# A change to a kernel

A Trainium2 kernel in Tile. Each change is traced through the code before it is run; then its result is given, and at the end why.

## The inputs

From the reference program:

~~~python
D_MODEL = 1024
BATCH = 1
SEQ = 256
DEPTH = 1
MEM_LEN = 256
NSA_HEADS = 8
NSA_GROUPS = 2
NSA_HPG = NSA_HEADS // NSA_GROUPS
NSA_DH = D_MODEL // 16
NSA_WIDTH = NSA_HEADS * NSA_DH
KV_WIDTH = NSA_GROUPS * NSA_DH
CMP_LEN = 32
CMP_STRIDE = 16
SEL_BLOCK = 64
SEL_TOP = 16
WINDOW = 512
NSA_QBLOCK = 64
CONV_WIDTH = D_MODEL // 2
CONV_K = 31
GLA_HEADS = 4
GLA_DK = D_MODEL // 16
GLA_DV = D_MODEL // 8
GLA_RANK = 16
GLA_TAU = 16.0
GLA_CHUNK = 64
REL_BUCKETS = 32
REL_MAX_DIST = 128
XA_HEADS = 4
XA_DH = D_MODEL // XA_HEADS
N_EXPERTS = 32
TOP_K = 4
D_EXPERT = D_MODEL
SWIGLU_ALPHA = 1.702
SWIGLU_LIMIT = 7.0
MOE_BLOCK = 128
N_BRANCH = 3
BRANCH_WIDTH = D_MODEL // 2
DEEPNORM_ALPHA = (2 * DEPTH) ** 0.25
DEEPNORM_BETA = (8 * DEPTH) ** -0.25
IN_SIZES = (NSA_WIDTH, 6 * KV_WIDTH, 3 * NSA_HEADS, 2 * CONV_WIDTH,
            GLA_HEADS * GLA_DK, GLA_HEADS * GLA_DK, GLA_HEADS * GLA_DV, GLA_RANK,
            GLA_HEADS * GLA_DV, N_BRANCH * D_MODEL)
~~~

The reference program's inputs, by name, type and shape:

~~~text
x: float32 [1, 256, 1024]
mem: float32 [1, 256, 1024]
rel_bias: float32 [32, 8]
w_in: float32 [1, 1024, 6952]
cmp_pe: float32 [1, 2, 32, 64]
cmp_w1: float32 [1, 2, 32, 64, 64]
cmp_b1: float32 [1, 2, 64]
cmp_w2: float32 [1, 2, 64, 64]
conv_w: float32 [1, 31, 512]
conv_b: float32 [1, 512]
conv_norm_g: float32 [1, 512]
conv_norm_b: float32 [1, 512]
gla_gate_w: float32 [1, 16, 256]
gla_gate_b: float32 [1, 256]
gla_norm_g: float32 [1, 128]
w_branch: float32 [1, 3, 512, 1024]
w_out: float32 [1, 1024, 1024]
xa_wq: float32 [1, 1024, 1024]
xa_wkv: float32 [1, 1024, 2048]
xa_wo: float32 [1, 1024, 1024]
router_w: float32 [1, 1024, 32]
router_b: float32 [1, 32]
expert_w_gu: float32 [1, 32, 1024, 2048]
expert_b_gu: float32 [1, 32, 2048]
expert_w_down: float32 [1, 32, 1024, 1024]
expert_b_down: float32 [1, 32, 1024]
norm_g: float32 [1, 3, 1024]
norm_b: float32 [1, 3, 1024]
~~~

## The kernel

This version passes the check below. Parts that the changes do not touch are left out, as marked.

~~~python
import math
from contextlib import ExitStack
import numpy as np
import concourse.bass as bass
import concourse.tile as tile
from concourse import mybir
import concourse._compat as _compat
def _warn_once_fixed(msg, *args, **kwargs):
    kwargs.pop("level", None)
_compat.warn_once_per_call_stack = _warn_once_fixed
_compat.log.warn_once_per_call_stack = _warn_once_fixed
try:
    bass.log.warn_once_per_call_stack = _warn_once_fixed
except Exception:
    pass
F32 = mybir.dt.float32
F32R = mybir.dt.float32r
I32 = mybir.dt.int32
U32 = mybir.dt.uint32
AF = mybir.ActivationFunctionType
ALU = mybir.AluOpType
AX = mybir.AxisListType
ENG = mybir.EngineType
PSUM = bass.MemoryType.PSUM
DRAM = bass.MemoryType.DRAM
P = 128
S = 256
D = 1024
E = 32
CAP = 64
ALPHA = 2.0 ** 0.25
NEG = -1.0e30
TAPS = 31
NCMP = 15
R0 = 6
PRIO = 3000
# ... lines 37 to 43 stand in the diff
    def __init__(self, tiles):
        self.tiles = tiles
    def __getitem__(self, key):
        _, t, s = key
        return self.tiles[t, s.start // 512][:, s.start % 512:s.start % 512 + s.stop - s.start]
HALVES = slice(0, 512), slice(512, 1024)
class Front:
    def __init__(self, tc, I):
        self.tc, self.nc, self.I = tc, tc.nc, I
        self.after, self.ahead, self.quick, self.pooled = [], [], 1, 0
    def copy(self, out, in_, scale=1.0):
        self.nc.scalar.activation(out, in_, AF.Copy, scale=scale)
    def split(self, h, l, src, scale=None):
        self.copy(h, src, scale=scale or 1.0)
        if scale:
            self.nc.vector.scalar_tensor_tensor(l, src, scale, h.bitcast(F32), op0=ALU.mult, op1=ALU.subtract)
        else:
            self.nc.vector.tensor_sub(l, src, h.bitcast(F32))
    def transpose(self, out, in_):
        k = in_.shape[0]
        self.nc.tensor.transpose(out, in_, self.ident[0:k, 0:k])
    def bank(self):
        return self.ps_s.tile([P, 512], F32, name="s")
    def gate(self, out, in_, scale=1.0):
        return self.nc.scalar.activation(out, in_, AF.Tanh, scale=scale / 2)
    def gated(self, out, gate, in_):
        self.nc.vector.scalar_tensor_tensor(out, gate, 1.0, in_, op0=ALU.add, op1=ALU.mult)
    def fetch(self, w, r0, c0, n, heads=False, parts=1):
        t = self.ring.tile([P, 4, 512], F32, name="w")
        at = 0
        for a, m in c0 if isinstance(c0, tuple) else ((c0, n),):
            if heads:
                for g in range(2):
                    self.nc.sync.dma_start(t[64 * g:64 * g + 64, :, at:at + m],
                                           w[S * g:S * g + S, a:a + m].rearrange("(j p) c -> p j c", p=64))
            else:
                for j in range(0, 4, 4 // parts):
                    k = j + 4 // parts
                    self.nc.sync.dma_start(t[:, j:k, at:at + m],
                                           w[r0 + j * P:r0 + k * P, a:a + m].rearrange("(j p) c -> p j c", p=P))
            at += m
        return t
    def wslot(self, w, r0, c0, n, pair=False, into=None, heads=False):
        t = self.ahead.pop() if self.ahead else self.fetch(w, r0, c0, n, heads)
        h, l = into or (self.wsp.tile([P, 4, 512], F32R, name=name) for name in ("wh", "wl"))
        if self.after:
            self.copy(h[0:1, :, 0:1], self.after.pop().bitcast(F32))
        with self.tc.high_priority(offset=PRIO):
            if self.quick:
                self.quick -= 1
                for j in range(4):
                    self.split(h[:, j, :n], l[:, j, :n], t[:, j, :n])
            elif pair:
                for j in range(4):
                    hv, lv = (a[:, j, :].rearrange("p (i g d) -> p i g d", i=4, g=2) for a in (h, l))
                    self.split(hv, lv, t[:, j, :].rearrange("p (g i d) -> p i g d", g=2, i=4))
            else:
                for j, eng in ((0, self.nc.vector), (2, self.nc.gpsimd if self.pooled else self.nc.vector)):
                    js = slice(j, j + 2)
                    self.copy(h[:, js, :n], t[:, js, :n])
                    eng.tensor_tensor(out=l[:, js, :n], in0=t[:, js, :n], in1=h[:, js, :n].bitcast(F32), op=ALU.subtract)
        return h, l
    def project(self, w, c0, n, outs, x, nslots=2, pair=False, small=False, heads=False):
        nc = self.nc
        xh, xl = x
        nb = 1 + max(o[0] for o in outs)
        banks = []
        for b in range(nb):
            banks.append(self.bank() if small else self.ps_b.tile([P, 512], F32, name="big"))
        seen = set()
        for s in range(nslots):
            wh, wl = self.wslot(w, s * 512, c0, n, pair, heads=heads)
            for j in range(4):
                kt = s * 4 + j
                last = kt == nslots * 4 - 1
                for o in outs:
                    b, off = o[0], o[1]
                    if o[2] == 'T':
                        ops = ((o[3](wh, j), xh[:, kt, :]), (o[3](wh, j), xl[:, kt, :]), (o[3](wl, j), xh[:, kt, :]))
                        dst = banks[b][:, off:off + S]
# ... lines 124 to 129 left out
                    for i, (l, r) in enumerate(ops):
                        self.last = nc.tensor.matmul(dst, l, r, start=(b not in seen), stop=(last and i == 2), skip_group_check=True)
                        seen.add(b)
# ... lines 133 to 158 left out
    def consts(self, cst, keep):
        nc, I = self.nc, self.I
        self.ident = cst.tile([P, P], F32, name="ident")
        self.ones = keep.tile([P, P], F32, name="ones")
        nc.vector.memset(self.ones[:], 1.0)
        b = self.bank()
        for _ in range(8):
# ... lines 166 to 176 left out
    def norm(self, pool, r, out, gb):
# ... lines 178 to 185 left out
        for s in HALVES:
            nc.vector.scalar_tensor_tensor(out(s), r[:, s], mv[:, 0:1], gb[:, 0, s], op0=ALU.subtract, op1=ALU.mult)
        for s in HALVES:
            nc.vector.scalar_tensor_tensor(out(s), out(s), rs[:, 0:1], gb[:, 1, s], op0=ALU.mult, op1=ALU.add)
    def rel_table(self, pool):
        nc, I = self.nc, self.I
# ... lines 192 to 213 left out
        nc, I = self.nc, self.I
# ... lines 215 to 227 left out
    def conv_in(self, pool):
        nc, I = self.nc, self.I
# ... lines 230 to 233 left out
        gb = self.projT(w, GATE0, self.x)
        for i in range(2):
            first = self.gate(sg[:, 2 * i:2 * i + 2, :], gb[i][:].rearrange("p (m t) -> p m t", m=2))
# ... lines 237 to 240 left out
    def conv_out(self, pool):
# ... lines 242 to 245 left out
        def tap(m, k, v):
            scale, shift = cp[:, m, k:k + 1], cp[:, m, TAPS:TAPS + 1]
            eng = nc.gpsimd if m == 3 else nc.vector
            if k == 0:
                eng.tensor_scalar(y[:, m, :], u[:, m, 0:S], scale, shift, op0=ALU.mult, op1=ALU.add)
            elif m == 3:
                eng.tensor_scalar_mul(v, u[:, m, k:k + S], scale)
                eng.tensor_tensor(out=y[:, m, :], in0=y[:, m, :], in1=v, op=ALU.add)
            else:
                eng.scalar_tensor_tensor(y[:, m, :], u[:, m, k:k + S], scale, y[:, m, :], op0=ALU.mult, op1=ALU.add)
        def end():
# ... lines 257 to 286 left out
        return end
    def gla_in(self, keep, pool):
        nc, I = self.nc, self.I
# ... lines 290 to 309 left out
    def misc_in(self, keep, pool):
        nc, I = self.nc, self.I
# ... lines 312 to 322 left out
        for kt in range(8):
            for i, (l, r) in enumerate(((mh, xh), (mh, xl), (ml, xh))):
# ... lines 325 to 332 left out
        self.ng = keep.tile([P, 2, 8, 3], F32, name="ng")
        nc.vector.tensor_scalar(self.ng[:].rearrange("p t h b -> p t (h b)"), b[:, 0:48].rearrange("p (t c) -> p t c", t=2), 0.5, 0.5,
                                op0=ALU.mult, op1=ALU.add)
# ... lines 336 to 349 left out
        for m in range(2):
            for t in range(2):
                nc.vector.tensor_tensor_scan(self.gB[:, m, t, :], self.ones[:], z[:, m, t * P:t * P + P], 0.0,
                                             op0=ALU.mult, op1=ALU.add)
    def gla(self, pool, opool):
        nc, I = self.nc, self.I
        lm = pool.tile([P, 6, 64], I32, name="lm")
        nc.gpsimd.dma_start(lm[:], I['levels'])
        at = pool.tile([P, 2, 4, P], F32, name="gat")
# ... lines 359 to 447 left out
    def nsa_in(self, pool):
        nc, I = self.nc, self.I
# ... lines 450 to 491 left out
        nc.vector.tensor_scalar(t2[:], t2[:], 0.044715, 1.0, op0=ALU.mult, op1=ALU.add)
# ... lines 493 to 567 left out
        acc, before, pts = {}, [], []
# ... lines 569 to 585 left out
        nc, I = self.nc, self.I
# ... lines 587 to 603 left out
    def out_proj(self, w, o, enter=None, after={}, into=None):
# ... lines 605 to 607 left out
        def part(s, c, ws, t):
            ts = slice(t * P, t * P + P)
            wh, wl = ws
            for j in range(4):
                kt = s * 4 + j
                for i, (l, r) in enumerate(((oh, wh), (oh, wl), (ol, wh))):
# ... lines 614 to 628 left out
    def residual(self, res, bank, t, c):
        cs = slice(c * 512, c * 512 + 512)
        self.nc.vector.scalar_tensor_tensor(res[:, t, cs], res[:, t, cs], ALPHA, bank[:], op0=ALU.mult, op1=ALU.add)
    def mem_in(self, m):
        mem = self.ring.tile([P, 2, D], F32, name="w")
        self.nc.sync.dma_start(mem[:], self.I['mem'].rearrange("(t p) d -> p t d", p=P))
        self.to_T(mem, 8, into=m)
    def four(self, out, banks, **kw):
        for i, b in enumerate(banks):
# ... lines 638 to 640 left out
    def queries(self, xo, q):
        for c in range(2):
            self.four(q[:, 4 * c:4 * c + 4, :], self.projT(self.I['xa_wq'], c * 512, xo), scale=1.0 / 16)
    def values(self, m, v, c):
        b = self.projN(self.I['xa_wkv'], D + c * 512, m)
# ... lines 646 to 684 left out
    def mixed(self, xo, v, pt):
        nc = self.nc
        oh, ol = xo
# ... lines 688 to 694 left out
class Moe:
    def __init__(self, f):
        self.f, self.nc, self.tc, self.I = f, f.nc, f.tc, f.I
    def prepare(self, cst, pool):
        nc, I, f = self.nc, self.I, self.f
# ... lines 700 to 707 left out
        for i, v in enumerate((self.gw, rw)):
            nc.vector.tensor_reduce(tot[:, i, :], v[:].rearrange("p k e -> p e k"), axis=AX.X, op=ALU.add)
# ... lines 710 to 739 left out
    def route(self, cst, wk, w, o, into, enter, r, x2h, row):
        nc, f = self.nc, self.f
        self.x2h, self.x2l = x2h, Rows({})
        rT = wk.tile([P, 8, S], F32, name="rT")
        st = wk.tile([P, 2, 2, 6], F32, name="st")
        mv = wk.tile([P, 2, 4], F32, name="mv")
        rs, shift, minus = (lambda t: mv[:, t, 1:2]), (lambda t: mv[:, t, 2:3]), (lambda t: mv[:, t, 3:4])
        cols = lambda c: slice(c * 512, c * 512 + 512)
        def rows(t, c, bank):
            f.residual(r, bank, t, c)
            nc.vector.bn_stats(st[:, t, c, :], r[:, t, cols(c)])
            if c:
                nc.vector.bn_aggr(mv[:, t, 0:2], st[:, t])
                f.rpow(wk, rs(t), mv[:, t, 1:2], 1e-5, 1)
# ... lines 754 to 772 left out
        def busy():
            b = f.ps_b.tile([P, 512], F32, name="big")
            for _ in range(6):
                nc.tensor.matmul(b[:], self.onesr[:], o[0][:, 0:2, :].rearrange("p k t -> p (k t)"), start=True, stop=True)
        lg, m4 = self.lg, self.m4
        rep = wk.tile([P, 2, E + 4], F32, name="rep")
        m8 = wk.tile([P, 2, 8], F32, name="m8")
        nm = wk.tile([P, 2], F32, name="nm")
        self.G = G = cst.tile([P, 2, E], F32, name="G")
        base = wk.tile([P, 2, E], F32, name="base")
# ... lines 783 to 785 left out
        def largest(t):
            v = lg[:, t, 0:E]
            nc.vector.scalar_tensor_tensor(v, lb[t][:, 0:E], rs(t), base[:, t, :], op0=ALU.mult, op1=ALU.add)
# ... lines 789 to 797 left out
        def between(bank):
# ... lines 799 to 804 left out
        banks = f.out_proj(w, o, enter, {(0, 0): lambda b: rows(0, 0, b), (0, 1): first_rows, (1, 0): between}, into)
# ... lines 806 to 821 left out
        M = wk.tile([P, 2, E], F32R, name="M")
# ... lines 823 to 836 left out
        nc.vector.scalar_tensor_tensor(posm[:], b[:, 0:2 * E].rearrange("p (t e) -> p t e", t=2), 1.0, M, op0=ALU.add, op1=ALU.mult)
        busy()
        def gate():
            nc.vector.scalar_tensor_tensor(G[:], posm[:], 0.0, G[:], op0=ALU.is_gt, op1=ALU.mult)
            sm = cst.tile([P, 2], F32, name="sm")
            nc.vector.tensor_reduce(sm[:], G[:], axis=AX.X, op=ALU.add)
# ... lines 843 to 845 left out
    def residual(self, gb, x2):
        nc, f = self.nc, self.f
        for i in range(2):
            dg = self.tile("xno", [P, D])
            for k in range(8):
                nc.vector.tensor_scalar_mul(dg[:, k * P:k * P + P], f.ident[:], f.rowc[:, 3 + 8 * i + k:4 + 8 * i + k])
            for c in range(2):
                b, s = self.pm.tile([P, 512], F32, name="m"), slice(c * 512, c * 512 + 512)
                nc.tensor.matmul(b[:], f.one[:].to_broadcast([P, P]), dg[:, s], start=True, stop=True)
                f.copy(gb[:, i, s], b[:])
        for t in range(2):
            for s in HALVES:
                self.nc.gpsimd.tensor_tensor(out=x2[:, t, s], in0=self.x2h[:, t, s].bitcast(F32),
                                             in1=self.x2l[:, t, s].bitcast(F32), op=ALU.add)
            for i, op in enumerate((ALU.mult, ALU.add)):
                self.nc.gpsimd.tensor_tensor(out=x2[:, t, :], in0=x2[:, t, :], in1=gb[:, i, :], op=op)
    def last_rows(self, gb, rows):
        for i in range(2):
            for c in range(2):
                b, s = self.pm.tile([P, 512], F32, name="m"), slice(c * 512, c * 512 + 512)
                self.nc.tensor.matmul(b[:], self.f.ident[0:2, i:i + 1].to_broadcast([2, P]), rows[:, s], start=True, stop=True)
                self.f.copy(gb[:, i, s], b[:])
    def add(self, x2, t):
        for c in range(2):
            self.nc.tensor.matmul(self.y[t][c][:], self.ia[:], x2[:, t, c * 512:c * 512 + 512], start=False, stop=False,
                                  skip_group_check=True)
    def load(self, e, last=False):
        W = {}
        for k in range(8):
            w = self.ring_of()
            self.nc.sync.dma_start(w[:].rearrange("p a b -> p (a b)"), self.I['expert_w_gu'][e, k * P:k * P + P, :])
            W[k] = w[:].rearrange("p a b -> p (a b)")
        for k in (0, 2, 1, 3):
            w = self.ring_of()
            v = w[:].rearrange("p a b -> p (a b)")
            rows = lambda a, z: self.I['expert_w_down'][e, (2 * k + a) * P:(2 * k + z) * P, :].rearrange("(j p) d -> p j d", p=P)
            for a, z in ((0, 1), (1, 2)) if last and k == 3 else ((0, 2),):
                self.nc.sync.dma_start(v[:, a * D:z * D].rearrange("p (j d) -> p j d", j=z - a), rows(a, z))
            for i in range(2):
                W[8 + 2 * k + i] = v[:, i * D:i * D + D]
        return W
    def biases(self, pool):
        nc, I = self.nc, self.I
# ... lines 889 to 893 left out
    def setup(self, cst):
        nc, f, t = self.nc, self.f, self.bt
        self.bd = self.tile("xno", [P, D])
# ... lines 897 to 905 left out
    def tile(self, name, shape, dt=F32, bufs=1):
        return (self.own if name == "ye" else self.wk).tile(shape, dt, name=name, bufs=bufs)
# ... lines 908 to 910 left out
    def onehot(self, pe, parts):
        for t in range(2):
            for e, base, n, c in parts:
                self.nc.vector.tensor_scalar(pe[t][:, c:c + n], self.io[:, 0:n], float(base), self.posm[:, t, e:e + 1],
                                             op0=ALU.add, op1=ALU.is_equal)
        return pe
    def take(self, pe, xn, c):
        b = self.pm.tile([P, 512], F32, name="m")
        n, s = pe[0].shape[1], slice(c * 512, c * 512 + 512)
        for i, (x, t) in enumerate(((self.x2h, 0), (self.x2l, 0), (self.x2h, 1), (self.x2l, 1))):
# ... lines 921 to 930 left out
    def scaled(self, out, in_, d, on_dve):
        g, t = (self.f.rowc[:, i + d:i + d + 1] for i in (3, 11))
        if on_dve:
            self.nc.vector.tensor_scalar(out, in_, g, t, op0=ALU.mult, op1=ALU.add)
        else:
            self.nc.scalar.activation(out, in_, AF.Identity, scale=g, bias=t)
    def gather_T(self, pe, xT, xT1, j):
        b = self.pm.tile([P, 512], F32, name="m")
        for v in range(2):
            d = 2 * j + v
            for i, (x, t) in enumerate(((self.x2h, 0), (self.x2l, 0), (self.x2h, 1), (self.x2l, 1))):
# ... lines 942 to 951 left out
    def gates(self, pe, parts, tag="pg"):
        pg = self.wk.tile([P, 2, P], F32, name="pg", tag=tag)
# ... lines 954 to 957 left out
    def gates_T(self, pg, pgT):
        b = self.pm.tile([P, 512], F32, name="m")
        for t in range(2):
            self.f.transpose(b[:, t * P:t * P + P], pg[:, t, :])
        self.f.copy(pgT[:], b[:, 0:S].rearrange("p (t q) -> p t q", t=2))
        return pgT
    def gates_of(self, e, pe, w):
        return self.gates_T(self.gates(pe, [(e, 0, c, w) for c in range(0, P, w)], "xTo"), self.tile("pgTo", [P, 2, P]))
    def places(self, blocks):
        return [self.gu() if w == CAP else self.pm.tile([P, 512], F32, name="m") for _, w in blocks]
    def gu(self):
        return [self.pgu.tile([P, 512], F32, name=name) for name in "gu"]
    def up(self, e, W, blocks, gus, between=(), lag=0):
        nc = self.nc
        at = 4
        picks = self.wk.tile([P, 512], F32R, name="pick", tag="gc")
        pick = picks[:, 0:P]
        nc.vector.tensor_scalar_mul(pick, self.half[:], self.sel[:, e:e + 1])
        if blocks[-1][1] != CAP:
            for c in (P, P + 128):
                nc.vector.tensor_scalar_mul(picks[:, c:c + 64], self.half[:, 0:64], 0.0)
            nc.vector.tensor_copy(picks[:, P + 64:P + 128], pick[:, 32:96].bitcast(F32))
        def part(gu, xT, w, k):
            for c in range(4):
                h, j = c % 2, c // 2
                dst = gu[j][w * h:w * h + w, :] if w == CAP else gu[w * c:w * c + w, :]
                nc.tensor.matmul(dst, xT[:, k, :], W[k][:, c * 512:c * 512 + 512], start=(k == 0),
                                 stop=(k == 7 and at != 7), skip_group_check=True)
        def bias(gu, w):
            for j in range(2):
                if w == CAP:
                    nc.tensor.matmul(gu[j][:], pick, self.bg[:, j, :], start=False, stop=(at == 7), skip_group_check=True)
                else:
                    nc.tensor.matmul(gu[:], picks[:, P + 64 - 64 * j:2 * P + 64 - 64 * j], self.bg[:, j, :],
                                     start=False, stop=(at == 7 and j == 1), skip_group_check=True)
        for step in range(8 + lag):
            now = [(gu, xT, w, step - lag * i) for i, (gu, (xT, w)) in enumerate(zip(gus, blocks))]
            for gu, xT, w, k in now:
                if 0 <= k < 8:
                    part(gu, xT, w, k)
            for gu, xT, w, k in now:
                if k == at:
                    bias(gu, w)
            for when, fn in between:
                if when == step:
                    fn()
        return gus
    def act(self, gu, w, uc):
        nc = self.nc
        n = 2 * w
        g, u = gu if w == CAP else (gu[0:64, :], gu[64:128, :])
        gc = self.tile("gc", [P, 512])
        sg = self.row(4)
        hs = [slice(0, 256), slice(256, 512)]
        def clip_g(s):
            nc.vector.tensor_scalar_min(gc[0:n, s], g[:, s], 7.0)
            nc.scalar.activation(sg[0:n, s], gc[0:n, s], AF.Sigmoid, scale=1.702)
        def clip_u(s):
            nc.vector.tensor_scalar(uc[0:n, s], u[:, s], 7.0, -7.0, op0=ALU.min, op1=ALU.max)
        def prod(s):
            nc.vector.tensor_mul(gc[0:n, s], gc[0:n, s], sg[0:n, s])
            nc.vector.scalar_tensor_tensor(uc[0:n, s], uc[0:n, s], 1.0, gc[0:n, s], op0=ALU.add, op1=ALU.mult)
        clip_g(hs[0])
        clip_u(hs[0])
        clip_g(hs[1])
        prod(hs[0])
        clip_u(hs[1])
        prod(hs[1])
        return uc
    def pick(self, e):
        pk = self.wk.tile([P, 64], F32, name="pk")
        self.nc.vector.tensor_scalar_mul(pk[:], self.half[:, 32:96], self.sel[:, e:e + 1])
        return pk
    def rows_up(self, W, xT, gu, pk, between=()):
        nc = self.nc
        for k in range(8):
            for c in range(4):
                nc.tensor.matmul(gu[32 * c:32 * c + 32, :], xT[:, k, :], W[k][:, c * 512:c * 512 + 512], start=(k == 0),
                                 stop=(k == 7), skip_group_check=True)
            if k == 4:
                for j in range(2):
                    nc.tensor.matmul(gu[64 * j:64 * j + 64, :], pk[:], self.bg[:, j, :].bitcast(F32), start=False, stop=False,
                                     skip_group_check=True)
# ... lines 1041 to 1049 stand in the diff
        for c in range(2):
# ... lines 1051 to 1061 stand in the diff
            src = b[:, 2 * i * n:(2 * i + 2) * n].rearrange("p (j s) -> p j s", j=2)
            if i:
                nc.vector.tensor_copy(hT[:, 2 * i:2 * i + 2, 0:n], src)
            else:
                f.copy(hT[:, 2 * i:2 * i + 2, 0:n], src)
        return hT
    def down(self, W, blocks, between=()):
        ks = (0, 1, 4, 5, 2, 3, 6, 7)
        for i, k in enumerate(ks):
            h, j = k // 4, k % 4
            for hT, w, pd in blocks:
                for c in range(2):
                    p0 = 64 * c + (0 if w == CAP else 32 * (i % 2))
                    self.nc.tensor.matmul(pd[p0:p0 + w, :], hT[:, j, h * w:h * w + w], W[8 + k][:, c * 512:c * 512 + 512],
                                          start=(i < P // (2 * w)), stop=(i >= 8 - P // (2 * w)), skip_group_check=True)
            for at, fn in between:
                if at == i:
                    fn()
    def combine(self, pgT, ye, alone=False, last=False):
        for t in range(2):
            for c in range(2):
                rows, v = (slice(64 * c, 64 * c + 64), 0) if alone else (slice(0, P), c)
                self.nc.tensor.matmul(self.y[t][c][:], pgT[rows, t, :], ye[rows, v, :], start=False, stop=last,
                                      skip_group_check=True)
    def block_up(self, e, W, xT, w):
# ... lines 1087 to 1094 stand in the diff
        self.f.copy(ye[:, 0:512], pd[:])
        self.combine(pgT, ye[:].rearrange("p (c d) -> p c d", c=2), True)
    def run(self, out, split):
        nc, tc, f = self.nc, self.tc, self.f
        compute = [ENG.PE, ENG.Activation, ENG.DVE]
        order = [(i + FIRST) % E for i in range(E)]
        def slots_from(e):
            pe = self.halves("pe", P)
            parts = [(order[e + i], 0, CAP, i * CAP) for i in range(2)]
            gates = [(order[e + i], i * CAP, i * CAP, CAP) for i in range(2)]
            return self.onehot(pe, parts), gates
        def gates_all():
            b = self.pm.tile([P, 512], F32, name="m")
            for t in range(2):
                f.transpose(b[0:E, t * P:t * P + P], self.G[:, t, :])
            nc.vector.tensor_copy(GT, b[0:E, 0:S])
        def bias(t):
            for h in range(2):
                nc.tensor.matmul(self.y[t][h][:], GT[:, t * P:t * P + P], self.bd[0:E, h * 512:h * 512 + 512],
                                 start=False, stop=False, skip_group_check=True)
        def busy():
            b = self.pm.tile([P, 512], F32, name="m")
            for _ in range(8):
                nc.tensor.matmul(b[:], self.x2h[:, 0, 0:P], self.x2h[:, 0, 0:512], start=True, stop=True)
        GT = self.tile("pgTo", [P, 2, P])[0:E, 0:2, :].rearrange("e t p -> e (t p)")
        xT = self.wk.tile([P, 8, P], F32, name="xT0", tag="xn")
        xT1 = self.tile("xT", [P, 8, P])
        pe = [self.wk.tile([P, S], F32R, name="pe0", tag=tag, bufs=n)[:] for tag, n in (("pe", 1), ("pgT", 2))]
        zero = self.wk.tile([1, P], F32R, name="zero", tag="pg")
        nc.vector.tensor_scalar_mul(zero[:], self.io[0:1, :], 0.0)
        for t in range(2):
            nc.vector.tensor_tensor(out=pe[t].rearrange("p (e s) -> p e s", e=4), in0=self.io[:, None, 0:CAP].to_broadcast([P, 4, CAP]),
                                    in1=self.posm[:, t, FIRST:FIRST + 4, None].to_broadcast([P, 4, CAP]), op=ALU.is_equal)
        self.gate()
        self.cnt = self.mcst.tile([1, E + 1], I32, name="cnt")
# ... lines 1130 to 1135 stand in the diff
                nc.tensor.matmul(self.y[t][c][:], zero[:], self.x2h[0:1, t, c * 512:c * 512 + 512], start=True, stop=False,
                                 skip_group_check=True)
        split()
        parts = [(order[e], e * CAP, e * CAP, CAP) for e in range(2)]
        pe0 = pe
        done, counts = None, {}
        def count(e):
# ... lines 1143 to 1155 stand in the diff
            hooks, pk = [], self.pick(x)
            n = counts.pop(e)
            if lead:
                pg = self.gates(pe, parts)
                pgT = self.tile("pgT", [P, 2, P], bufs=2)
                hooks.append((5, lambda: self.gates_T(pg, pgT)))
            if ahead:
                pe1, parts1 = slots_from(e + 1)
                if e > 1:
                    xn1 = self.tile("xn", [P, D])
            if first:
# ... lines 1167 to 1183 stand in the diff
                    for h in range(2):
                        self.take(pe1, xn1, h)
                if done:
                    self.combine(*done)
            def turns():
                if ahead and e > 1:
                    return [(4, lambda: self.turn(xn1, xT1, 0)), (6, lambda: self.turn(xn1, xT1, 1))]
                return []
# ... lines 1192 to 1241 stand in the diff
                engines = compute + [ENG.SP]
                most = nc.values_load(self.cnt[0:1, E:E + 1], engines=engines, min_val=0, max_val=S)
            if not lead:
                done = pgT, self.ye[:]
            if ahead:
                pe, parts = pe1, parts1
                xT = xT1
        self.combine(*done, last=True)
# ... lines 1250 to 1256 stand in the diff
        self.block_down(e, W, peo, rest, 32, "ye")
    def over_take(self, peo, name="xno"):
        xo, xTo = self.tile(name, [P, D]), self.tile("xTo", [P, 8, 32])
        self.gather(peo, xo, xTo)
        return xTo
    def remainder(self, e, engines):
        n = self.nc.values_load(self.cnt[0:1, e:e + 1], engines=engines, min_val=0, max_val=S)
        with self.tc.If(n > 96):
            W = self.load(e)
            for base in (96, 160, 224):
                w = min(CAP, S - base)
                pe = self.onehot([v[:, 0:w] for v in self.halves("pe", P)], [(e, base, w, 0)])
                xT = self.tile("xT", [P, 8, P])[:, :, 0:w]
                self.gather(pe, self.tile("xn", [P, D]), xT)
                self.block_down(e, W, pe, self.block_up(e, W, xT, w), w)
    def finish(self, gb, o, out):
        nc, f, y = self.nc, self.f, self.y
        mv = self.tile("mv", [P, 2, 4])
        mean, rs, shift = (lambda t, i=i: mv[:, t, i:i + 1] for i in (0, 2, 3))
        part = lambda t, a, z: y[t][a // 512][:, a % 512:a % 512 + z - a]
        def shifted(t):
            nc.vector.scalar_tensor_tensor(shift(t), mean(t), -1.0, rs(t), op0=ALU.mult, op1=ALU.mult)
        for t in range(2):
            st = self.tile("st", [P, 2, 6], bufs=2)
            for c in range(2):
                nc.vector.bn_stats(st[:, c, :], y[t][c][:])
                if t and not c:
                    shifted(0)
            nc.vector.bn_aggr(mv[:, t, 0:2], st[:])
            f.rpow(self.wk, rs(t), mv[:, t, 1:2], 1e-5, 1)
        for own, t, a, z in FIN:
            s, v = slice(a, z), o[:, t, a:z]
            if own:
                nc.vector.scalar_tensor_tensor(v, part(t, a, z), mean(t), gb[:, 0, s], op0=ALU.subtract, op1=ALU.mult)
                nc.vector.scalar_tensor_tensor(v, v, rs(t), gb[:, 1, s], op0=ALU.mult, op1=ALU.add)
            else:
                if t:
                    shifted(1)
                nc.scalar.activation(v, part(t, a, z), AF.Identity, scale=rs(t), bias=shift(t))
                for i, op in enumerate((ALU.mult, ALU.add)):
                    nc.gpsimd.tensor_tensor(out=v, in0=v, in1=gb[:, i, s], op=op)
        for t, a, z in FIO:
            nc.sync.dma_start(out[t * P:t * P + P, a:z], o[:, t, a:z])
def hybrid_layer(tc, I, out):
    nc = tc.nc
    f = Front(tc, I)
    with ExitStack() as top:
        cst = top.enter_context(tc.tile_pool(name="cst", bufs=1))
        f.ring = top.enter_context(tc.tile_pool(name="ring", bufs=R0, side="right"))
        f.dram = top.enter_context(tc.tile_pool(name="dram", bufs=1, space=DRAM))
        front = ExitStack()
        f.ps_s = front.enter_context(tc.tile_pool(name="ps_s", bufs=4, space=PSUM, side="right"))
        psb = ExitStack()
        f.ps_b = psb.enter_context(tc.tile_pool(name="ps_b", bufs=4, space=PSUM))
        f.wsp = front.enter_context(tc.tile_pool(name="wsp", bufs=2))
        mix = ExitStack()
        keep = mix.enter_context(tc.tile_pool(name="keep", bufs=1))
        f.consts(cst, keep)
        xn = f.ring.tile([P, 2, D], F32, name="w")
        xv = I['x'].rearrange("(t p) d -> p t d", p=P)
        for c in range(2):
            for t in range(2):
                nc.sync.dma_start(xn[:, t, c * 512:c * 512 + 512], xv[:, t, c * 512:c * 512 + 512])
            if c == 0:
                f.ahead = [f.fetch(I['w_in'], 0, GATE0, 512, parts=4)]
        with tc.high_priority(offset=2 * PRIO):
            f.x = f.to_T(xn, 8, keep, "x")
        f.after = [f.x[0][0:1, k, 0:4, None] for k in (7, 3)]
        outs = mix.enter_context(tc.tile_pool(name="outs", bufs=2))
        mgp = mix.enter_context(tc.tile_pool(name="mgp", bufs=2))
        conv, glas = ExitStack(), ExitStack()
        nsa1 = mix.enter_context(tc.tile_pool(name="nsa1", bufs=1))
        glap = glas.enter_context(tc.tile_pool(name="glap", bufs=1))
        convp = conv.enter_context(tc.tile_pool(name="convp", bufs=1, side="right"))
        f.conv_in(convp)
        rows3 = keep.tile([19, P], F32, name="rows3")
        nc.sync.dma_start(rows3[0:2, :], I['gla_gate_b'].rearrange("a (m p) -> (a m) p", p=P))
        nc.sync.dma_start(rows3[2:3, :], I['cmp_b1'].rearrange("k d -> (k d)")[None, :])
        for i, name in enumerate(('norm_g', 'norm_b')):
            nc.sync.dma_start(rows3[3 + 8 * i:11 + 8 * i, :], I[name][1, :].rearrange("(k p) -> k p", p=P))
# ... lines 1337 to 1341 left out
        f.conv_cols(glap, keep)
        skew = f.rel_table(glap)
        f.misc_in(keep, glap)
        f.gla_in(keep, glap)
# ... lines 1346 to 1356 left out
        with tc.high_priority(offset=2 * PRIO):
            oa = f.nsa(np_, outs, wide)
        nsap.close()
        merged = keep.tile([P, 8, S], F32, name="merged")
# ... lines 1361 to 1363 left out
        mh = keep.tile([P, 8, S], F32R, name="xh")
        ml = keep.tile([P, 8, S], F32R, name="xl")
# ... lines 1366 to 1375 left out
        with tc.tile_pool(name="resp", bufs=1, reuse_waits="tile") as rp:
            gb = rp.tile([P, 2, D], F32, name="gb")
            f.bcast_rows(gb[:, 0, :], I['norm_g'][0:1, :])
            f.bcast_rows(gb[:, 1, :], I['norm_b'][0:1, :])
            res = rp.tile([P, 2, D], F32, name="res")
# ... lines 1381 to 1383 left out
            for t in range(2):
                for c in range(2):
                    f.residual(res, banks[t * 2 + c], t, c)
                f.norm(rp, res[:, t, :], lambda s: x1[:, t, s], gb)
# ... lines 1388 to 1397 left out
        xo = eight(region("xoh", F32R)), eight(region("xol", F32R))
        xap = xa.enter_context(tc.tile_pool(name="xap", bufs=1, reuse_waits="tile"))
        f.four(kT[:, 0:4, :], k0)
        f.to_T(x1, 8, into=xo)
        f.four(kT[:, 4:8, :], f.keys(1, mem))
        f.queries(xo, q)
# ... lines 1404 to 1410 left out
        f.mixed(xo, v, pt)
        x2h = x2pool.tile([P, 2048], F32R, name="w")[:].rearrange("p (t d) -> p t d", t=2)
        manual = lambda: top.enter_context(tc.manual_schedule())
        with tc.tile_pool(name="rtp", bufs=1, reuse_waits="tile") as rtp:
            moe.route(cst, rtp, I['xa_wo'], xo, last, manual, x1, x2h, row)
# ... lines 1416 to 1425 left out
        moe.wk = wk = mo.enter_context(tc.tile_pool(name="wk", bufs=1, reuse_waits="tile"))
        moe.pgu = mo.enter_context(tc.tile_pool(name="pgu", bufs=1, space=PSUM, side="right", reuse_waits="tile"))
        moe.pm = mo.enter_context(tc.tile_pool(name="pm", bufs=2, space=PSUM, side="right", reuse_waits="tile"))
# ... lines 1429 to 1431 left out
        def ring_of(keep=False):
            i = seq[0]
            while keep and order[i % len(order)] is f.ring:
                i += 1
            p = order[i % len(order)]
            if keep:
                order[:] = [order[(seq[0] + k) % len(order)] for k in range(len(order))]
                order.remove(p)
                seq[0] = 0
            else:
                seq[0] += 1
            return p.tile([P, 4, 512], F32, name="w")
        moe.ring_of, moe.row = ring_of, row
        moe.run(out, split)
        mo.close()
_INS = ['x', 'mem', 'rel_bias', 'w_in', 'cmp_pe', 'cmp_w1', 'cmp_b1', 'cmp_w2', 'conv_w', 'conv_b', 'conv_norm_g',
        'conv_norm_b', 'gla_gate_w', 'gla_gate_b', 'gla_norm_g', 'w_branch', 'w_out', 'xa_wq', 'xa_wkv', 'xa_wo',
        'router_w', 'router_b', 'expert_w_gu', 'expert_b_gu', 'expert_w_down', 'expert_b_down', 'norm_g', 'norm_b']
# ... lines 1450 to 1477 left out
def kernel(**inputs):
# ... lines 1479 to 1486 left out
    out = nc.dram_tensor("out_0_dram", (1, S, D), F32, kind="ExternalOutput").ap()
# ... lines 1488 to 1491 left out
~~~

## The check

Each version is built for the chip and then run in the instruction-level simulator with its race detector on. The run must end, and the outputs must be finite and agree with the reference within bounds. A version can fail by a data race, a semaphore race, a deadlock, NaN or inf, wrong values, a read of memory that it has not written, or a refusal by the build. The simulator fills memory that was never written with NaN and refuses most reads of bytes that still belong to an earlier tile. Tile gives a tile its slot at its first write; tiles of one tag take their slots in the order in which the code first writes them, while other ready work may be reordered; a deadlock over slots is found when the kernel is built. The race detector takes semaphore waits and drains, with what follows from them, as order. Queue order serves between TensorE's matmuls and transposes, except in the row-tile case below; on another engine it does not order a compute instruction's write after an earlier compute instruction's read, whatever the distance. It also counts as data races, when nothing orders them, two engines on one PSUM bank and 32-partition quadrant, reads included; two matmuls from different row tiles of one tiling mode into one bank and quadrant; and two Pool instructions in which different Q7 cores both read or both write the same 16 partitions, the cores being counted from each operand's start partition. A wait on an engine's compute instruction covers its earlier compute instructions. Most reads of SBUF or PSUM bytes last written under another tensor's name are refused, padding included.

## Change 1, to the kernel above

~~~diff
--- before.py
+++ after.py
@@ -37,7 +37,7 @@
 RA, RB = 4, 7
 GATE0 = 1816
 FIRST = 16
-MID = 20
+MID = 6
 FIN = (0, 0, 512, 1024), (1, 0, 0, 512), (0, 1, 768, 1024), (1, 1, 0, 512), (1, 1, 512, 768)
 FIO = (0, 0, 512), (0, 512, 1024), (1, 0, 512), (1, 512, 1024)
 class Rows:
@@ -1041,9 +1041,8 @@
             for when, fn in between:
                 if when == k:
                     fn()
-    def rows_down(self, W, uc, r, between=()):
+    def rows_down(self, W, hT, r, between=()):
         nc = self.nc
-        hT = self.hT_of(uc, 32)
         pd = self.pm.tile([P, 512], F32, name="m")
         self.down(W, [(hT, 32, pd)], between)
         ye = self.ye[r:r + 32]
@@ -1051,11 +1050,12 @@
             self.f.copy(ye[:, c, :], pd[64 * c + 32:64 * c + 64, :])
         for c in range(2):
             nc.vector.tensor_add(ye[:, c, :], ye[:, c, :], pd[64 * c:64 * c + 32, :])
-    def hT_of(self, uc, w):
+    def hT_of(self, uc, w, hT=None):
         nc, f = self.nc, self.f
         n = 2 * w
         b = self.pm.tile([P, 512], F32, name="m")
-        hT = self.wk.tile([P, 4, P], F32, name="hT")
+        if hT is None:
+            hT = self.tile("hT", [P, 4, P])
         for i in range(2):
             for j in (2 * i, 2 * i + 1):
                 f.transpose(b[:, j * n:j * n + n], uc[0:n, j * P:j * P + P])
@@ -1087,8 +1087,9 @@
         blocks = [(xT, w)]
         gu = self.up(e, W, blocks, self.places(blocks))[0]
         return self.act(gu, w, self.tile("uc", [P, 512], bufs=2))
-    def block_down(self, e, W, pe, uc, w, name="xno"):
-        pgT = self.gates_of(e, pe, w)
+    def block_down(self, e, W, pe, uc, w, name="xno", pgT=None):
+        if pgT is None:
+            pgT = self.gates_of(e, pe, w)
         pd = self.pm.tile([P, 512], F32, name="m")
         self.down(W, [(self.hT_of(uc, w), w, pd)])
         ye = self.tile(name, [P, D])
@@ -1130,6 +1131,7 @@
         nc.vector.tensor_copy(self.cnt[:, 0:E], self.cf[:])
         nc.vector.tensor_reduce(self.cnt[:, E:E + 1], self.cf[:], axis=AX.X, op=ALU.max)
         xT2 = xT, xT1
+        tc.mark_branch_hint_location("early", "LikelyTaken", engines=[ENG.PE])
         self.gather_T(pe, *xT2, 0)
         for t in range(2):
             for c in range(2):
@@ -1143,13 +1145,15 @@
             counts[e] = nc.values_load(self.cnt[0:1, order[e]:order[e] + 1], engines=compute, min_val=0, max_val=S)
         def soon(label):
             tc.mark_branch_hint_location(label, "LikelyTaken", engines=[ENG.PE])
+        def rows_of(keep=False):
+            return self.ring_of(keep)[:].rearrange("p a b -> p (a b)").rearrange("p (t d) -> p t d", t=2)
         count(0)
         for e in range(E):
-            if e == MID:
-                gb, x2 = (self.ring_of(True)[:].rearrange("p a b -> p (a b)").rearrange("p (t d) -> p t d", t=2) for _ in range(2))
-                self.residual(gb, x2)
             x = order[e]
             W = self.load(x, e == E - 1)
+            if e == MID:
+                gb, x2 = rows_of(), rows_of()
+                self.residual(gb, x2)
             first, end, lead = e == 0, e == E - 1, e % 2 == 0
             c = 0 if lead else CAP
             ahead = not lead and not end
@@ -1167,17 +1171,18 @@
                 for j, at in ((1, 0), (2, 2), (3, 4)):
                     hooks.append((at, lambda j=j: self.gather_T(pe0, *xT2, j)))
                 hooks.append((5, gates_all))
-            if e in (MID + 2, MID + 4):
-                self.add(x2, (e - MID) // 2 - 1)
-                if e == MID + 2:
-                    for i, name in enumerate(('norm_g', 'norm_b')):
-                        nc.gpsimd.dma_start(x2[i:i + 1, 0, :], self.I[name][2:3, :])
-            if e == MID + 6:
-                self.last_rows(gb, x2[0:2, 0, :])
+            if e == MID + 1:
+                for t in range(2):
+                    self.add(x2, t)
+            if end:
+                ends = self.tile("xno", [P, D])
+                for i, name in enumerate(('norm_g', 'norm_b')):
+                    nc.gpsimd.dma_start(ends[i:i + 1, :], self.I[name][2:3, :])
+                gb, o = rows_of(True), rows_of(True)
+                self.last_rows(gb, ends[0:2, :])
             if not end:
                 count(e + 1)
             bank, other = self.gu()
-            following = "rest" if end else f"more{e + 1}"
             product = lambda gu: self.act(gu, 32, self.tile("uc", [P, 512], bufs=2))
             def middle():
                 if ahead and e > 1:
@@ -1192,50 +1197,52 @@
             def upper(gu, i, between=()):
                 self.rows_up(W, xT[:, :, c + 32 * i:c + 32 * i + 32], gu, pk, between)
             if first:
-                with tc.If(n > 32):
+                with tc.If(n > 32, label="early"):
                     self.early(x, W, 32)
                     with tc.If(n > CAP):
                         self.early(x, W, CAP)
                 upper(bank, 0, hooks)
                 for t in range(2):
                     bias(t)
-                soon(following)
                 self.ye = self.tile("ye", [P, 2, 512])
                 nc.vector.memset(self.ye[:], 0.0)
                 uc = product(bank)
                 middle()
-                self.rows_down(W, uc, c, turns())
+                self.rows_down(W, self.hT_of(uc, 32), c, turns())
             else:
+                soon(f"more{e}")
+                upper(bank, 0, hooks)
                 with tc.If(n > 32, label=f"more{e}") as some:
                     soon(f"most{e}")
-                    upper(bank, 0, hooks)
                     peo = self.onehot(self.halves("peo", 32), [(x, CAP, 32, 0)])
                     uc = product(bank)
                     upper(other, 1)
                     uc2 = product(other)
                     with tc.If(n > CAP, label=f"most{e}") as many:
-                        xo, xTo = self.tile("xno", [P, D]), self.tile("xTo", [P, 8, 32])
+                        xo = self.tile("xno", [P, D])
                         for h in range(2):
                             self.take(peo, xo, h)
                         middle()
+                        both = self.tile("hT", [P, 4, P])
+                        hT = self.hT_of(uc, 32, both[:, :, 0:64])
+                        pgTo = self.gates_of(x, peo, 32)
+                        xTo = self.tile("xTo", [P, 8, 32])
                         for h in range(2):
                             self.turn(xo, xTo, h)
+                        hT2 = self.hT_of(uc2, 32, both[:, :, 64:128])
                         self.rows_up(W, xTo, bank, pk)
-                        self.rows_down(W, uc, c, turns())
                         rest = self.act(bank, 32, self.tile("xno", [P, D])[:, 0:512])
-                        self.rows_down(W, uc2, c + 32)
-                        self.block_down(x, W, peo, rest, 32)
+                        self.rows_down(W, hT, c, turns())
+                        self.rows_down(W, hT2, c + 32)
+                        self.block_down(x, W, peo, rest, 32, pgT=pgTo)
                     with many.Else():
-                        soon(following)
                         middle()
-                        self.rows_down(W, uc, c, turns())
-                        self.rows_down(W, uc2, c + 32)
+                        self.rows_down(W, self.hT_of(uc, 32), c, turns())
+                        self.rows_down(W, self.hT_of(uc2, 32), c + 32)
                 with some.Else():
-                    soon(following)
-                    upper(bank, 0, hooks)
                     uc = product(bank)
                     middle()
-                    self.rows_down(W, uc, c, turns())
+                    self.rows_down(W, self.hT_of(uc, 32), c, turns())
             if done and lead:
                 done = None
             if end:
@@ -1250,7 +1257,7 @@
         with tc.If(most > 96, label="rest"):
             for e in range(E):
                 self.remainder(e, engines)
-        self.finish(gb, x2, out)
+        self.finish(gb, o, out)
     def early(self, e, W, base):
         peo = self.onehot(self.halves("peo", 32), [(e, base, 32, 0)])
         rest = self.block_up(e, W, self.over_take(peo, "ye"), 32)
~~~

### Trace

1. The hunks, in order.
 - `MID` goes from 20 to 6.
 - `rows_down` takes a finished `hT`. `hT_of` takes an optional destination, else one tile of tag `hT`.
 - `block_down` takes an optional `pgT`.
 - A hint for label `early` is placed before the first `gather_T`.
 - `gb, x2` become ordinary ring tiles taken after `load(6)`. Both `add` calls move to e = 7.
 - At e = 31 a new `ends` tile (tag `xno`) gets two Pool DMAs, and `gb, o` are taken with `keep=True`.
 - `following` and its hints go. `upper(bank, 0, hooks)` moves in front of the `more{e}` test.
 - The `many` branch is reordered around tags `hT`, `xTo`, `pgTo`, `xno`.
 - `finish` gets `o`.

2. Ring count at e = 6. One `load` takes 8 + 4 = 12 tiles. The passing code kept two slots out and still loaded 12, so the rotation holds at least 14. After `load(6)` the count is 84; `gb` and `x2` are tiles 84 and 85, so 14 are live with W(6). `load(7)` takes tiles 86 to 97. Would it need x2's slot before `add` is written? A slot comes round after N tiles, so x2's comes at 85 + N, at least 99, past 97. Tile 84 + N is at least 98, in `load(8)`, after e = 7. With N of at least 14 both close.

3. Who writes `x2` and `gb` before use? `residual(gb, x2)` copies both `gb[:, i, s]` halves from PSUM, and Pool writes `x2[:, t, s]` for both t and both halves. `add` reads `x2[:, t, c*512:...]`, all written. The Pool instructions start at partition 0 and span 128, so each core handles its own 16 partitions throughout. The matmuls use `start=False` on `self.y`, opened by the `zero[:]` matmuls before the loop and closed by `combine(*done, last=True)`. Nothing reads y until `finish`, so an earlier addition is the same sum.

4. Kept slots at e = 31. `gb, o = rows_of(True), rows_of(True)` now follows `load(x, e == E - 1)`; formerly the keep preceded the load. Could the kept slot be one of W(31)? `ring_of(True)` skips entries with `order[i % len(order)] is f.ring` and takes the next pool. The count is 32·12 + 2 = 386. If the skip passed all free entries, `gb`, written by `last_rows` before `rows_up(31)`, would wait for a slot released only later: a slot deadlock. The list `order` stands in left-out lines. The printed constants `R0 = 6` and `RA, RB = 4, 7` suggest 17 entries, and 386 mod 17 is 12. Were the list ring, RA, RB in sequence, entries 12 to 16 would be RB and free. That layout is not printed, so this is a residual risk, not a finding.

5. `o` has no write before `finish`, so it takes no slot until then, after the `rest` block. `FIN` covers t = 0: 512–1024 and 0–512; t = 1: 768–1024, 0–512 and 512–768. Every byte the four `FIO` DMAs read is written first. `order.remove(p)` withdraws one entry of `gb`'s pool from the later `remainder` loads, so they do not ask for its slot.

6. `ends`: `nc.gpsimd.dma_start(ends[i:i + 1, :], ...)` fills rows 0 and 1, 1024 columns each. `last_rows` reads `rows[:, s]` with two rows, against `ident[0:2, i:i + 1]`: no unwritten row is read. The dtypes match, F32 on both sides. The next `xno` is `xo` inside `most31`, written after those matmuls, and Tile orders the reuse. The DMA is plain, which the Trainium skill's DMA page allows from GpSimd.

7. The hoisted `upper(bank, 0, hooks)`. Formerly both branches issued it; now it runs once on each path. `bank` is then read by `product(bank)` in either branch. The hook `self.gates_T(pg, pgT)` also runs once, and `pgT` has two slots, so the previous pair's `pgT` is still there for `self.combine(*done)` in `middle`. At e = 3, `turns()` overwrites xT1 while `xT` is that same tile; the reads are `upper(bank, 0)` and `upper(other, 1)`, both before `rows_down(..., turns())`. Closed.

8. The `many` branch, tag by tag.
 - `both` is [P,4,128] of tag `hT`. The first call has n = 64 and fills columns 0:64 for j 0..3; the second fills 64:128. `down` reads `hT[:, j, h*32:h*32+32]`, columns 0 to 63 of each view, all written.
 - The third `hT` comes from `block_down` through `self.hT_of(uc, w)`, after `rows_down(W, hT2, c + 32)` has read the last of `both`. One slot suffices.
 - `gates_of` uses a `pg` tile of tag `xTo`, 2·128·4 = 1024 bytes. It is consumed by the transposes before `xTo = self.tile("xTo", [P, 8, 32])`, also 1024 bytes, is written by `turn`. The old order was the reverse; either is serial.
 - `pgTo` is held until `combine` in `block_down`. No other `pgTo` tile is made between, since `pgT=pgTo` skips `gates_of`.
 - `xno`: `xo` is read by `turn`, then `rest` is written by `act`, then `hT_of` reads `rest`, then `ye` is made. No tile is needed after its successor's first write.

9. Is `bank` rewritten too soon? `rows_up(W, xTo, bank, pk)` follows `uc = product(bank)`, and `uc2` is in the second `uc` slot. `act(bank, ...)` then precedes the two `rows_down` calls, which touch only `pm` banks. With two `pm` slots, `pd` holds one and each `turn` in `between` borrows the other; each `hT_of` bank is evacuated before the next. Closed.

10. Row tiles in PSUM. `hT_of` transposes 64 partitions from partition 0 in both views, so there is no second row tile in that bank. `add` and the normal `combine` contract 128 rows. `combine(..., True)` sends rows 64c only to `y[t][c]`, so one y bank never sees both 64-row tiles. Nothing new here.

11. Hints. `soon(f"more{e}")` precedes the `If` with that label, `most{e}` is inside it, and `early` matches its new label. `rest` keeps a label without a hint. A hint carries no data. What the builder requires of an unhinted label is not printed.

12. Other calls. `early` passes `"ye"` in the same position, and `remainder` leaves `pgT` unset, so both take the old path. SBUF tags do not grow: `hT` keeps its shape and `ends` shares `xno`.

13. Weighing. No printed line gives a race, an unwritten read or a changed sum. The riskiest new access is `gb` on a kept ring slot at e = 31, after W(31). The removal and rotation in `ring_of` support it where a non-`f.ring` entry is free, but the order list is unseen. Next is the shared `both` tile, closed by `rows_down(W, hT2, c + 32)` before `block_down`. The forecast is a pass, with a slot deadlock as the main alternative.

Verdict before the run: it passes the check (chance of passing: 75 in 100).

### Result

The version passed the check. It also gave the right result on a Trainium2 chip.

## Why change 1 passed

A near version deadlocked:

~~~text
DeadlockException: Deadlock detected!
Tile w_7840 (needed by I-7841, InstDMACopy from kernel.py::876) is waiting for a slot of tag 'w' (without tag= or offset=, a tile's tag is its name) of pool 'rmb0' (bufs=1); all of that tag's slots are held by w_7346.
If the tiles on a line above must be live at the same time, raise bufs= for their tag or give some of them another tag.
  line 1494, in kernel: with _tile.TileContext(nc) as tc:
~~~

From that version to this one:

~~~diff
--- before.py
+++ after.py
@@ -1150,9 +1150,9 @@
         count(0)
         for e in range(E):
-            if e == MID:
-                x2 = rows_of()
-                self.residual(rows_of(), x2)
             x = order[e]
             W = self.load(x, e == E - 1)
+            if e == MID:
+                gb, x2 = rows_of(), rows_of()
+                self.residual(gb, x2)
             first, end, lead = e == 0, e == E - 1, e % 2 == 0
             c = 0 if lead else CAP
@@ -1172,6 +1172,7 @@
                     hooks.append((at, lambda j=j: self.gather_T(pe0, *xT2, j)))
                 hooks.append((5, gates_all))
-            if e in (MID + 2, MID + 4):
-                self.add(x2, (e - MID) // 2 - 1)
+            if e == MID + 1:
+                for t in range(2):
+                    self.add(x2, t)
             if end:
                 ends = self.tile("xno", [P, D])
~~~

The riskiest place is the lifetime of `x2` in the weight rotation. `x2` comes from `ring_of`, the same tiles `load` uses, and it is released only after `add(x2, t)`. A load that comes round to its slot before `add` is written must wait for a matmul still to come.

Each load takes 12 tiles. In this version `load(6)` ends the count at 84, so `gb` and `x2` are tiles 84 and 85 and `load(7)` takes 86 to 97. With at least 14 slots, `x2`'s slot returns at 99 or later, in `load(8)` or after. `if e == MID + 1:` writes both `add` calls at e = 7, before that.

The near version took `x2` as tile 72, before `load(6)`, and added at `MID + 2` and `MID + 4`, that is e = 8 and 10. Its slot thus had to survive `load(6)`, `load(7)`, `load(8)` and, for the second half, loads 9 and 10, up to tile 133. The message shows an `InstDMACopy` whose tile `w_7840` waits for tag `w` of pool `rmb0` (bufs=1), held by `w_7346`. Line 876 is the `expert_w_gu` copy in `load`, so the waiting tile is a weight; the holder is, by elimination, `x2`, the one tile in the differing lines that is read after a later load. The holder's release, the matmuls of `add`, was written after that load. The rule, from the check and the message: under `tc.manual_schedule()`, a slot must be freed by work written before its next user needs it, unless that work can run without waiting for that user.

The trace in hindsight. The forecast was right. Step 2 decided it: it counted 84 tiles, put `x2` at 85 and `load(7)` at 86 to 97, and set the slot's return at 99 or later. The near run shows this hazard is real. Step 13 instead ranked the kept `gb` slot at e = 31 as riskiest; the pass settles that doubt for this build. 

Steps 4 and 13 rested on the left-out `order` list; the 17 entries were a guess. Step 9 rested on `turn`, and step 11 on the builder's treatment of hints, neither printed; the successful build settles the `pm` slots of the one and the unhinted label of the other. The bound of 14 slots in step 2 is inferred from the earlier code, not printed.

To carry over. When a long-lived tile is drawn from a rotating weight ring, count the tiles each load takes between its allocation and its last reader, and check that this reader is written before the load that comes round to its slot.
